# Hybrid transformer block with retention, gated delta heads, cross-attention and feed-forward

A Trainium2 kernel in Tile, and a series of changes to it. Each change is traced through the code, then its result is given.

`dense` streams weight pieces in by DMA, splits each into a high part (ScalarE) and a low part (the engine in `lo_eng`, VectorE at first), and accumulates three matmuls per block in the banks of `acc()` before an evacuation function takes each result. In the gated delta phase `qkv_proj` stores the q, k and v tiles of the heads, two tiles per call, and `gdn_head` builds decay factors, inverts a triangular matrix over the `lv` loop, and then carries a state `S` through four chunks of 128 tokens. Short-lived matmul results go through the four banks of `ws()`, and most head tiles come from `tmp`, which gives a tag two slots. The framework derives all semaphores from which instruction reads and writes which tile. A tile takes its slot at its first write, in code order within its tag, and gives it back after its last access.

## The inputs

The reference program's inputs, by name, type and shape:

~~~text
x: float32 [1, 512, 1024]
c: float32 [1, 1024]
w_ada: float32 [1, 1024, 6144]
b_ada: float32 [1, 6144]
g_norm1: float32 [1, 1024]
w_in: float32 [1, 1024, 11264]
b_branch: float32 [1, 2048]
w_proj_sb: float32 [1, 1024, 1024]
w_proj_ret: float32 [1, 2048, 1024]
w_out: float32 [1, 1024, 1024]
g_norm2: float32 [1, 1024]
w_ffn_in: float32 [1, 1024, 5632]
w_ffn_out: float32 [1, 2816, 1024]
g_final: float32 [1024]
mem_2: float32 [1, 256, 1024]
norm_g_2: float32 [1, 6, 1024]
w_in_2: float32 [1, 1024, 3080]
gdn_conv_w_2: float32 [1, 4, 1536]
gdn_a_log_2: float32 [1, 4]
gdn_dt_bias_2: float32 [1, 4]
gdn_norm_g_2: float32 [1, 128]
cfm_dw_w_2: float32 [1, 31, 512]
cfm_dw_b_2: float32 [1, 512]
cfm_ln_g_2: float32 [1, 512]
cfm_ln_b_2: float32 [1, 512]
w_out_2: float32 [1, 1024, 1024]
mem_norm_g_2: float32 [1, 1024]
xa_w_q_2: float32 [1, 1024, 1024]
xa_w_kv_2: float32 [1, 1024, 2048]
xa_w_o_2: float32 [1, 1024, 1024]
ffn_w_up_2: float32 [1, 1024, 5632]
ffn_conv_w_2: float32 [1, 3, 5632]
ffn_conv_b_2: float32 [1, 5632]
ffn_w_down_2: float32 [1, 2816, 1024]
~~~

## The kernel

This version passes the check below. Parts that the changes do not touch are left out, as marked.

~~~python
from contextlib import ExitStack
import numpy as np
import concourse.bass as bass
import concourse.tile as tile
from concourse import mybir
F32 = mybir.dt.float32
F32R = mybir.dt.float32r
AF = mybir.ActivationFunctionType
ALU = mybir.AluOpType
PSUM = bass.MemoryType.PSUM
T = 512
D = 1024
EPS = 1e-6
SB_SCALE = 64 ** -0.5
_PCOLS = [
    ("c", 8), ("b_ada", 48), ("g1", 8), ("bbr", 16), ("g2", 8), ("gf", 8), ("gmem", 8), ("ng", 48),
    ("gcw", 48), ("gng", 1), ("cw", 124), ("cb", 4), ("lng", 4), ("lnb", 4), ("fcw", 132), ("fcb", 44),
    ("dtb", 4), ("alog", 4),
]
_POFF = {}
_n = 0
for _name, _w in _PCOLS:
    _POFF[_name] = _n
    _n += _w
NPAR = _n
# ... lines 26 to 32 left out
def build(tc, I, out, stop=None, dbg=None):
    with ExitStack() as ctx:
        try:
            _build(ctx, tc, I, out, stop, dbg)
        except Stop:
            pass
def _build(ctx, tc, I, out, stop, dbg):
    nc = tc.nc
    V, A, G, PE, SY = nc.vector, nc.scalar, nc.gpsimd, nc.tensor, nc.sync
    class Phase:
        def __init__(self, name, bufs):
            self.cm = tc.tile_pool(name=name, bufs=bufs, reuse_waits="tile")
            self.pool, self.open = self.cm.__enter__(), True
            ctx.callback(self.close)
        def close(self):
            if self.open:
                self.open = False
                self.cm.__exit__(None, None, None)
    def dump(name, parts):
        if dbg is not None:
            dbg(name, parts)
    def stage(name):
        if stop == name:
            raise Stop()
    if True:
        con = ctx.enter_context(tc.tile_pool(name="con", bufs=1))
        wp = ctx.enter_context(tc.tile_pool(name="wp", bufs=3))
        ap_ = ctx.enter_context(tc.tile_pool(name="ap", bufs=1))
        xp = ctx.enter_context(tc.tile_pool(name="xp", bufs=1))
        dr = ctx.enter_context(tc.tile_pool(name="dr", bufs=1, space=bass.MemoryType.DRAM))
        sm = ctx.enter_context(tc.tile_pool(name="sm", bufs=2))
        pacc = ctx.enter_context(tc.tile_pool(name="pacc", bufs=4, space=PSUM))
        pw = ctx.enter_context(tc.tile_pool(name="pw", bufs=4, space=PSUM))
        def acc():
            return pacc.tile([128, 512], F32, tag="acc", name="acc")
        def ws():
            return pw.tile([128, 512], F32, tag="w", name="w")
        pv = con.tile([128, NPAR], F32, name="pv")
        SY.dma_start(pv, I["pv"])
        idn = con.tile([128, 128], F32, name="idn")
        SY.dma_start(idn, I["cst"][:, 0:128])
        ones = con.tile([128, 128], F32, name="ones")
        G.memset(ones, 1.0)
        mhalf = con.tile([128, 16], F32, name="mhalf")
        G.memset(mhalf, -0.5)
        def par(name, i=0, n=1):
            o = _POFF[name] + i
            return pv[:, o:o + n]
        def f32(t):
            return t.bitcast(F32)
        def atile(j, lo):
            n = f"a{'l' if lo else 'h'}{j}"
            return ap_.tile([128, 512], F32R, tag=n, name=n)
        def xtile(j):
            return xp.tile([128, 512], F32, tag=f"x{j}", name=f"x{j}")
        def split(hi, lo, src, scale=None):
            if scale is None:
                A.activation(hi, src, AF.Copy)
                V.tensor_tensor(lo, src, f32(hi), ALU.subtract)
            else:
                if isinstance(scale, float):
                    A.activation(hi, src, AF.Copy, scale=scale)
                else:
                    A.activation(hi, src, AF.Identity, scale=scale)
                V.scalar_tensor_tensor(lo, src, scale, f32(hi), ALU.mult, ALU.subtract)
        lo_eng = [V]
        def piece(W, c, k0, nk):
            raw = wp.tile([128, 1024], F32, tag="raw", name="raw")
            n = nk * 256
            SY.dma_start(raw[:, :n], W[c, :, k0 * 256:k0 * 256 + n])
            hi = wp.tile([128, 1024], F32R, tag="whi", name="whi")
            lo = wp.tile([128, 1024], F32R, tag="wlo", name="wlo")
            A.activation(hi[:, :n], raw[:, :n], AF.Copy)
            lo_eng[0].tensor_tensor(lo[:, :n], raw[:, :n], f32(hi[:, :n]), ALU.subtract)
            return hi, lo
        def kpieces(kt):
            return [(k0, min(4, kt - k0)) for k0 in range(0, kt, 4)]
        def dense(W, c, acts, evac, k_base=0):
            kt = len(acts)
            n = acts[0][0].shape[-1]
            ps = [acc(), acc()]
            for k0, nk in kpieces(kt):
                hi, lo = piece(W, c, k_base + k0, nk)
                for j in range(2):
                    for k in range(nk):
                        ah, al = acts[k0 + k]
                        wh = hi[:, k * 256 + j * 128:k * 256 + j * 128 + 128]
                        wl = lo[:, k * 256 + j * 128:k * 256 + j * 128 + 128]
                        first, last = k0 + k == 0, k0 + k == kt - 1
                        PE.matmul(ps[j][:, :n], wh, ah, start=first, stop=False)
                        PE.matmul(ps[j][:, :n], wh, al, start=False, stop=False)
                        PE.matmul(ps[j][:, :n], wl, ah, start=False, stop=last)
            for j in range(2):
                evac(j, ps[j][:, :n])
# ... lines 127 to 145 left out
        def mm3(o, lh, ll, rh, rl, start, stop):
            PE.matmul(o, lh, rh, start=start, stop=False)
            PE.matmul(o, lh, rl, start=False, stop=False)
            PE.matmul(o, ll, rh, start=False, stop=stop)
        def tok_sums(sq, nb=4):
            ps = ws()
            for b in range(nb):
                PE.matmul(ps[:, b:b + 1], sq[:, b * 128:b * 128 + 128], ones[:, 0:1], start=True, stop=True)
            return ps
        def inv_sqrt(ps, n, scale, eps=EPS):
            v = sm.tile([128, 16], F32, tag="v", name="v")
            r = sm.tile([128, 16], F32, tag="r", name="r")
            V.tensor_scalar(v[:, :n], ps[:, :n], scale, eps, ALU.mult, ALU.add)
            G.tensor_tensor(r[:, :n], v[:, :n], mhalf[:, :n], ALU.pow)
            return r
        def bcast(col, nb=4):
            ps = ws()
            for b in range(nb):
                PE.matmul(ps[:, b * 128:b * 128 + 128], col[:, b:b + 1].to_broadcast([128, 128]), idn,
                          start=True, stop=True)
            return ps
        class SumSq:
            def __init__(self, pool, tag, n=512):
                self.pool, self.tag, self.n, self.acc = pool, tag, n, None
            def add(self, src, scale=1.0):
                if self.acc is None:
                    self.acc = self.pool.tile([128, self.n], F32, tag=self.tag + "a", name=self.tag + "a", bufs=1)
                    A.activation(self.acc, src, AF.Square, scale=scale)
                else:
                    s = self.pool.tile([128, self.n], F32, tag=self.tag, name=self.tag)
                    A.activation(s, src, AF.Square, scale=scale)
                    V.tensor_tensor(self.acc, self.acc, s, ALU.add)
        csil = con.tile([128, 8], F32, name="csil")
        A.activation(csil, par("c", 0, 8), AF.Tanh, scale=0.5)
        V.scalar_tensor_tensor(csil, csil, 1.0, par("c", 0, 8), ALU.add, ALU.mult)
        V.tensor_scalar(csil, csil, 0.5, None, ALU.mult)
        mod = con.tile([128, 48], F32, name="mod")
        def ada(q, pool):
            a = pool.tile([128, 1024], F32, tag="ada", name="ada", bufs=1)
            for k in range(8):
                w = wp.tile([128, 1024], F32, tag="raw", name="raw")
# ... lines 187 to 189 left out
                else:
                    V.scalar_tensor_tensor(a, w, csil[:, k:k + 1], a, ALU.mult, ALU.add)
            ps = ws()
            for j in range(8):
                PE.matmul(ps[:, j:j + 1], a[:, j * 128:j * 128 + 128], ones[:, 0:1], start=True, stop=True)
            V.tensor_tensor(mod[:, q * 8:q * 8 + 8], ps[:, 0:8], par("b_ada", q * 8, 8), ALU.add)
        sb = Phase("sb", 2)
        p = sb.pool
        xs = [xtile(j) for j in range(8)]
        for j in range(8):
            SY.dma_start(xs[j], I["xT"][j * 128:j * 128 + 128, :])
        neg = p.tile([128, 128], F32, name="neg", bufs=1)
        SY.dma_start(neg, I["cst"][:, 128:256])
        ss = SumSq(p, "rc")
        for j in range(8):
            ss.add(xs[j])
        R = bcast(inv_sqrt(tok_sums(ss.acc), 4, 1.0 / D))
        for j in range(8):
# ... lines 208 to 210 left out
        gs = con.tile([128, 8], F32, name="gs")
# ... lines 212 to 217 left out
        osb = [tuple(p.tile([128, 512], F32R, tag=f"o{s}{j}", name=f"o{s}{j}", bufs=1) for s in "hl")
               for j in range(8)]
        def sb_proj(g):
            def t3(nm):
                return p.tile([128, 512], F32R, tag=nm, name=nm, bufs=3)
            q, k, v = [], [], []
            def ev(dst, nm, scale):
                def f(j, ps):
                    t = (t3(nm + "h"), t3(nm + "l"))
                    split(t[0], t[1], ps, scale)
                    dst.append(t)
                return f
# ... lines 230 to 233 left out
        def sb_attn(g, q, k, v):
            for pr in range(2):
# ... lines 236 to 242 left out
                for u in units:
                    z = ws()
                    for hh, i, off in u:
                        r = slice(64 * hh, 64 * hh + 64)
                        w = (i + 1) * 128
                        mm3(z[:, off:off + w], qh[r, i * 128:i * 128 + 128], ql[r, i * 128:i * 128 + 128],
                            kh[r, 0:w], kl[r, 0:w], True, True)
                        V.tensor_tensor(z[:, off + w - 128:off + w], z[:, off + w - 128:off + w], neg, ALU.add)
                    l = p.tile([128, 512], F32, tag="l", name="l", bufs=3)
# ... lines 252 to 255 left out
                    rc = p.tile([128, 512], F32, tag="rc", name="rc", bufs=2)
                    a = p.tile([128, 512], F32, tag="a", name="a", bufs=5)
                    for hh, i, off in u:
# ... lines 259 to 261 left out
                        a_at[hh, i] = a[:, off:off + w]
                    V.tensor_tensor(rc, z, rc, ALU.subtract)
                    A.activation(a, rc, AF.Exp)
                at = {}
                for u in ([(0, 0, 0)], [(0, 1, 0), (0, 3, 384)], [(1, 0, 0)], [(1, 1, 0), (1, 3, 384)],
                          [(0, 2, 0), (1, 2, 256)]):
                    ps = ws()
                    for hh, j, off in u:
                        for i in range(j, 4):
                            PE.transpose(ps[:, off + (i - j) * 128:off + (i - j) * 128 + 128],
                                         a_at[hh, i][:, j * 128:j * 128 + 128], idn)
                    th = p.tile([128, 512], F32R, tag="ath", name="ath", bufs=5)
                    tl = p.tile([128, 512], F32R, tag="atl", name="atl", bufs=5)
# ... lines 275 to 277 left out
                for hh in range(2):
                    ps = ws()
                    for j in range(4):
                        vh, vl = (t[:, (j % 2) * 256 + pr * 128:(j % 2) * 256 + pr * 128 + 128] for t in v[j // 2])
# ... lines 282 to 295 left out
        for c in range(4):
            gts = []
            def ev_g(j, ps):
                t = p.tile([128, 512], F32, tag="l", name="l", bufs=3)
                A.activation(t, ps, AF.Sigmoid, bias=par("bbr", 2 * c + j))
                gts.append(t)
            def ev_m(j, ps):
                m = mg[2 * c + j] = xtile(2 * c + j)
                V.tensor_tensor(m, ps, gts[j], ALU.mult)
            dense(I["w_in"], 36 + c, h, ev_g)
# ... lines 306 to 311 left out
        cs = p.tile([128, 512], F32, name="cs", bufs=1)
        SY.dma_start(cs, I["rot"][0])
        sn = p.tile([128, 512], F32, name="sn", bufs=1)
        SY.dma_start(sn, I["rot"][1])
        ar = [p.tile([128, 512], F32, name=f"ar{j}", bufs=1) for j in range(8)]
        def rot_evac(dst, nm):
            got = {}
            def f(j, ps):
# ... lines 320 to 322 left out
                for s in range(2):
                    t1 = p.tile([128, 512], F32, tag="t1", name="t1")
                    t2 = p.tile([128, 512], F32, tag="t2", name="t2")
                    V.tensor_tensor(t1, got[0], sn if s else cs, ALU.mult)
                    V.tensor_tensor(t2, got[1], cs if s else sn, ALU.mult)
                    V.tensor_tensor(t1, t1, t2, ALU.add if s else ALU.subtract)
                    t = (p.tile([128, 512], F32R, tag=f"{nm}h{s}", name=f"{nm}h{s}", bufs=1),
                         p.tile([128, 512], F32R, tag=f"{nm}l{s}", name=f"{nm}l{s}", bufs=1))
# ... lines 331 to 333 left out
        for hd in range(4):
            dm = p.tile([128, 512], F32, tag="dm", name="dm")
            SY.dma_start(dm, I["dmask"][hd])
            q, k, v = [], [], {}
            dense(I["w_in"], 12 + hd, h, rot_evac(q, "q"))
            dense(I["w_in"], 16 + hd, h, rot_evac(k, "k"))
            for c in range(2):
                def ev_v(b, ps):
                    t = (p.tile([128, 512], F32R, tag=f"vh{c}{b}", name=f"vh{c}{b}", bufs=1),
                         p.tile([128, 512], F32R, tag=f"vl{c}{b}", name=f"vl{c}{b}", bufs=1))
                    split(t[0], t[1], ps)
                    v[c, b] = t
                dense_tok(I["w_in"], 20 + 2 * hd + c, h, ev_v)
            st = []
            for j in range(4):
                n = 512 - 128 * j
                ps = ws()
                for kk in range(2):
                    mm3(ps[:, :n], k[kk][0][:, j * 128:j * 128 + 128], k[kk][1][:, j * 128:j * 128 + 128],
                        q[kk][0][:, j * 128:512], q[kk][1][:, j * 128:512], kk == 0, kk == 1)
                s = p.tile([128, 512], F32, tag="t1", name="t1")
                V.tensor_tensor(s[:, :n], ps[:, :n], dm[:, :n], ALU.mult)
                t = (p.tile([128, n], F32R, tag=f"sh{j}", name=f"sh{j}", bufs=1),
                     p.tile([128, n], F32R, tag=f"sl{j}", name=f"sl{j}", bufs=1))
                split(t[0], t[1], s[:, :n])
                st.append(t)
            ss = SumSq(p, "t2")
            o = []
            for e in range(4):
                ps = ws()
                for j in range(4):
                    vh, vl = (t[:, (j % 2) * 256 + (e % 2) * 128:(j % 2) * 256 + (e % 2) * 128 + 128]
                              for t in v[e // 2, j // 2])
                    mm3(ps[:, j * 128:512], vh, vl, st[j][0], st[j][1], j == 0, j == 3)
                t = p.tile([128, 512], F32, tag=f"oo{e}", name=f"oo{e}", bufs=1)
                A.activation(t, ps, AF.Copy)
                ss.add(t)
                o.append(t)
            R = bcast(inv_sqrt(tok_sums(ss.acc), 4, 1.0 / 512))
# ... lines 373 to 375 left out
            def ev_gate(j, ps):
                e = len(og)
                sg = p.tile([128, 512], F32, tag="t1", name="t1")
                A.activation(sg, ps, AF.Silu)
                V.tensor_tensor(sg, sg, o[e], ALU.mult)
                t = (p.tile([128, 512], F32R, tag=f"gh{e}", name=f"gh{e}", bufs=1),
                     p.tile([128, 512], F32R, tag=f"gl{e}", name=f"gl{e}", bufs=1))
                split(t[0], t[1], sg)
                og.append(t)
            for c in range(2):
                dense(I["w_in"], 28 + 2 * hd + c, h, ev_gate)
            if hd == 0:
                dump("og0", [f32(t[0]) for t in og])
            for c in range(4):
                def ev_r(j, ps):
                    a = ar[2 * c + j]
                    if hd == 0:
                        A.activation(a, ps, AF.Copy)
                    else:
                        V.tensor_tensor(a, ps, a, ALU.add)
                dense(I["w_proj_ret"], c, og, ev_r, k_base=4 * hd)
        dump("ar", ar)
        stage("ret")
        for c in range(4):
            def ev_b(j, ps):
                m = mg[2 * c + j]
                t = p.tile([128, 512], F32, tag="t1", name="t1")
                A.activation(t, ps, AF.Sigmoid, bias=par("bbr", 8 + 2 * c + j))
                V.tensor_tensor(t, t, ar[2 * c + j], ALU.mult)
                V.tensor_tensor(m, m, t, ALU.add)
# ... lines 406 to 412 left out
        p = ff.pool
        xs = [xtile(j) for j in range(8)]
        for j in range(8):
            SY.dma_start(xs[j], I["xT"][j * 128:j * 128 + 128, :])
        ss = SumSq(p, "sq")
        for c in range(4):
            def ev_x(j, ps):
                x = xs[2 * c + j]
                V.scalar_tensor_tensor(x, ps, mod[:, 16 + 2 * c + j:17 + 2 * c + j], x, ALU.mult, ALU.add)
                ss.add(x)
            dense(I["w_out"], c, ms, ev_x)
        dump("x2", xs)
        stage("x2")
        gs2 = con.tile([128, 8], F32, name="gs2")
        V.scalar_tensor_tensor(gs2, mod[:, 32:40], 1.0, par("g2", 0, 8), ALU.add, ALU.mult)
        R = bcast(inv_sqrt(tok_sums(ss.acc), 4, 1.0 / D))
        h = [(atile(j, 0), atile(j, 1)) for j in range(8)]
        for j in range(8):
            t = p.tile([128, 512], F32, tag="t1", name="t1")
# ... lines 432 to 435 left out
        for c in range(11):
            sgs = []
            def ev_a(j, ps):
                sg = p.tile([128, 512], F32, tag="t1", name="t1")
                A.activation(sg, ps, AF.Silu)
                sgs.append(sg)
            def ev_u(j, ps):
                sg = sgs[j]
                V.tensor_tensor(sg, sg, ps, ALU.mult)
                i = 2 * c + j
                t = (p.tile([128, 512], F32R, tag=f"hh{i}", name=f"hh{i}", bufs=1),
                     p.tile([128, 512], F32R, tag=f"hl{i}", name=f"hl{i}", bufs=1))
                split(t[0], t[1], sg)
                hid.append(t)
            dense(I["w_ffn_in"], c, h, ev_a)
            dense(I["w_ffn_in"], 11 + c, h, ev_u)
        ss = SumSq(p, "sq")
        s2 = SumSq(p, "sr")
        gg = con.tile([128, 8], F32, name="gg")
        V.tensor_tensor(gg, par("gf", 0, 8), par("ng", 0, 8), ALU.mult)
        h = [(atile(j, 0), atile(j, 1)) for j in range(8)]
        for c in range(4):
            def ev_x(j, ps):
                i = 2 * c + j
                x = xs[i]
                V.scalar_tensor_tensor(x, ps, mod[:, 40 + i:41 + i], x, ALU.mult, ALU.add)
                split(h[i][0], h[i][1], x, gg[:, i:i + 1])
                ss.add(x)
                s2.add(x, scale=par("gf", i))
            dense(I["w_ffn_out"], c, hid, ev_x)
        dump("x3", xs)
        p1, p2 = tok_sums(ss.acc), tok_sums(s2.acc)
        r3 = con.tile([128, 4], F32, name="r3")
        r0 = con.tile([128, 4], F32, name="r0")
# ... lines 470 to 476 left out
        R0 = con.tile([128, 512], F32, name="R0")
        A.activation(R0, bcast(r0), AF.Copy)
        R = bcast(r3)
        for j in range(8):
            V.scalar_tensor_tensor(xs[j], xs[j], par("gf", j), R, ALU.mult, ALU.mult)
        dump("xf", xs)
        spill = dr.tile([D, T], F32, name="spill")
# ... lines 484 to 490 left out
        mk = p.tile([128, 9 * 128], F32, name="mk", bufs=1)
        SY.dma_start(mk, I["cst"][:, 256:256 + 9 * 128])
        utri, mcau = mk[:, 0:128], mk[:, 128:256]
        def lvl(i):
            m = mk[:, 256 + i * 128:384 + i * 128]
            return m.unsqueeze(1).to_broadcast([128, 4, 128])
        def c4(t):
            return t.rearrange("p (n c) -> p n c", n=4)
        w8 = p.tile([128, 64], F32, name="w8", bufs=1)
        SY.dma_start(w8, I["w_in_2ab"])
        w8h = p.tile([128, 64], F32R, name="w8h", bufs=1)
        w8l = p.tile([128, 64], F32R, name="w8l", bufs=1)
        split(w8h, w8l, w8)
        ps = acc()
        for k in range(8):
            mm3(ps[:8], w8h[:, k * 8:k * 8 + 8], w8l[:, k * 8:k * 8 + 8], h[k][0], h[k][1], k == 0, k == 7)
        ab = p.tile([8, 512], F32, name="ab", bufs=1)
        V.tensor_tensor(ab, ps[:8], R0[:8], ALU.mult)
        ps = ws()
        for n in range(4):
            PE.transpose(ps[:, n * 8:n * 8 + 8], ab[:, n * 128:n * 128 + 128], idn[:8, :8])
        def s16(nm):
            return p.tile([128, 16], F32, name=nm, bufs=1)
        abv = ps[:, :32].rearrange("p (n s h) -> p s h n", s=2, h=4)
        def hn(t):
            return t.rearrange("p (h n) -> p h n", h=4)
# ... lines 517 to 519 left out
        ea = p.tile([128, 4], F32, name="ea", bufs=1)
# ... lines 521 to 534 left out
        V.tensor_tensor(beta, t1, t2, ALU.mult)
        ps = ws()
        PE.matmul(ps[:, 0:16], utri, gl_, start=True, stop=True)
        PE.matmul(ps[:, 16:32], ones, gl_, start=True, stop=True)
        gc, negc, kd, egl = s16("gc"), s16("negc"), s16("kd"), s16("egl")
        V.tensor_copy(gc, ps[:, 0:16])
        A.activation(egl, ps[:, 16:32], AF.Exp)
        V.tensor_tensor(kd, ps[:, 16:32], gc, ALU.subtract)
        A.activation(kd, kd, AF.Exp)
        A.activation(negc, gc, AF.Exp)
        V.tensor_scalar(negc, negc, -1.0, None, ALU.mult)
        def qkv_proj(grp, store):
            def ev(j, ps):
                i = 2 * grp + j
                hd, b = divmod(i, 3)
                ci = p.tile([128, 515], F32, tag="ci", name="ci")
                G.memset(ci[:, 0:3], 0.0)
                V.tensor_tensor(ci[:, 3:515], ps, R0, ALU.mult)
                y = p.tile([128, 512], F32, tag="cy", name="cy")
                cb = b * 4 + hd
                def tap(k):
                    return par("gcw", k * 12 + cb)
                A.activation(y, ci[:, 3:515], AF.Identity, scale=tap(3))
                for k in range(3):
                    V.scalar_tensor_tensor(y, ci[:, k:k + 512], tap(k), y, ALU.mult, ALU.add)
                t = p.tile([128, 512], F32, tag=f"s{'qkv'[b]}", name="s", bufs=4)
                A.activation(t, y, AF.Tanh, scale=0.5)
                V.scalar_tensor_tensor(t, t, 1.0, y, ALU.add, ALU.mult)
                store[hd, b] = t
            dense(I["w_in_2"], grp, h, ev)
        ogd = {}
        def gdn_head(hd, q, k, v):
            cols = slice(hd * 4, hd * 4 + 4)
            def col(t, n):
                return t[:, hd * 4 + n:hd * 4 + n + 1]
            def tmp(nm, bufs=2):
                return p.tile([128, 512], F32, tag=nm, name=nm, bufs=bufs)
            def tiny(nm):
                return p.tile([128, 8], F32, tag=nm, name=nm)
            ps = ws()
            for s, t in enumerate((q, k)):
                sq = tmp("gsq", 1)
                A.activation(sq, t, AF.Square)
                for n in range(4):
                    PE.matmul(ps[:, s * 4 + n:s * 4 + n + 1], sq[:, n * 128:n * 128 + 128], ones[:, 0:1],
                              start=True, stop=True)
            s2_, r2 = tiny("s2_"), tiny("r2")
            V.tensor_scalar(s2_, ps[:, 0:8], 4 * EPS, None, ALU.add)
# ... lines 583 to 586 left out
            V.tensor_tensor(br[:, :4], beta[:, cols], rk, ALU.mult)
            V.tensor_tensor(br2[:, :4], br[:, :4], rk, ALU.mult)
            V.tensor_tensor(kdr[:, :4], kd[:, cols], rk, ALU.mult)
            gcb = bcast(gc[:, cols])
            dec, qe = tmp("dec"), tmp("qe")
            A.activation(qe, gcb, AF.Exp)
            for n in range(4):
                V.tensor_scalar(dec[:, n * 128:n * 128 + 128], gcb[:, n * 128:n * 128 + 128], col(gc, n), 0.0,
                                ALU.subtract, ALU.min)
            A.activation(dec, dec, AF.Exp)
            G.tensor_tensor(c4(dec), c4(dec), mcau.unsqueeze(1).to_broadcast([128, 4, 128]), ALU.mult)
            G.tensor_tensor(qe, qe, q, ALU.mult)
            kt, vt = ws(), ws()
            for n in range(4):
                sl = slice(n * 128, n * 128 + 128)
                PE.transpose(kt[:, sl], k[:, sl], idn)
                PE.transpose(vt[:, sl], v[:, sl], idn)
            ke, kdt, vr = tmp("ke", 1), tmp("kdt"), tmp("vr", 1)
            for n in range(4):
                sl = slice(n * 128, n * 128 + 128)
                A.activation(ke[:, sl], kt[:, sl], AF.Copy, scale=col(negc, n))
                A.activation(kdt[:, sl], kt[:, sl], AF.Copy, scale=kdr[:, n:n + 1])
                A.activation(vr[:, sl], vt[:, sl], AF.Copy, scale=rv[:, n:n + 1])
            g1, g2 = ws(), ws()
            for n in range(4):
                sl = slice(n * 128, n * 128 + 128)
                PE.matmul(g1[:, sl], k[:, sl], k[:, sl], start=True, stop=True)
                PE.matmul(g2[:, sl], k[:, sl], q[:, sl], start=True, stop=True)
            U, AT = tmp("U"), tmp("AT")
            for n in range(4):
                sl = slice(n * 128, n * 128 + 128)
                V.scalar_tensor_tensor(U[:, sl], g1[:, sl], br2[:, n:n + 1], dec[:, sl], ALU.mult, ALU.mult)
                V.scalar_tensor_tensor(AT[:, sl], g2[:, sl], rk[:, n:n + 1], dec[:, sl], ALU.mult, ALU.mult)
            ib = idn.unsqueeze(1).to_broadcast([128, 4, 128])
            Dm = tmp("Dm")
            G.tensor_tensor(c4(Dm), c4(U), lvl(0), ALU.mult)
            W, Tt = tmp("W"), tmp("Tt")
            V.tensor_tensor(c4(W), ib, c4(Dm), ALU.subtract)
            ps = ws()
            for n in range(4):
                sl = slice(n * 128, n * 128 + 128)
                PE.transpose(ps[:, sl], Dm[:, sl], idn)
            V.tensor_tensor(c4(Tt), ib, c4(ps), ALU.subtract)
            for lv in range(1, 7):
                Dm = tmp("Dm")
                G.tensor_tensor(c4(Dm), c4(U), lvl(lv), ALU.mult)
                ps = ws()
                for n in range(4):
                    sl = slice(n * 128, n * 128 + 128)
                    PE.matmul(ps[:, sl], Dm[:, sl], Tt[:, sl], start=True, stop=True)
                Y = tmp("Y")
                A.activation(Y, ps, AF.Copy)
                if lv < 6:
                    ps = ws()
                    for n in range(4):
                        sl = slice(n * 128, n * 128 + 128)
                        PE.matmul(ps[:, sl], W[:, sl], Y[:, sl], start=True, stop=True)
                    Tn = tmp("Tt")
                    V.tensor_tensor(Tn, Tt, ps, ALU.subtract)
                    Tt = Tn
                ps = ws()
                for n in range(4):
                    sl = slice(n * 128, n * 128 + 128)
                    PE.matmul(ps[:, sl], Y[:, sl], W[:, sl], start=True, stop=True)
                Wn = tmp("W")
                V.tensor_tensor(Wn, W, ps, ALU.subtract)
                W = Wn
            ps, ps2 = ws(), ws()
            for n in range(4):
                sl = slice(n * 128, n * 128 + 128)
                PE.matmul(ps[:, sl], W[:, sl], vr[:, sl], start=True, stop=True)
                PE.matmul(ps2[:, sl], ke[:, sl], W[:, sl], start=True, stop=True)
            u, tk = tmp("u"), tmp("tk")
            for n in range(4):
                sl = slice(n * 128, n * 128 + 128)
                A.activation(u[:, sl], ps[:, sl], AF.Copy, scale=br[:, n:n + 1])
            A.activation(tk, ps2, AF.Copy)
            op = acc()
            S = None
            for n in range(4):
                sl = slice(n * 128, n * 128 + 128)
                if n == 0:
                    vn = u[:, sl]
                else:
                    ps = ws()
                    PE.matmul(ps[:, 0:128], tk[:, sl], S, start=True, stop=True)
                    vn = p.tile([128, 128], F32, tag="vn", name="vn")
                    V.scalar_tensor_tensor(vn, ps[:, 0:128], br[:, n:n + 1], u[:, sl], ALU.mult, ALU.add)
                    PE.matmul(op[:, sl], S, qe[:, sl], start=True, stop=False)
                PE.matmul(op[:, sl], vn, AT[:, sl], start=n == 0, stop=True)
                if n < 3:
                    ps = ws()
                    PE.matmul(ps[:, 0:128], kdt[:, sl], vn, start=True, stop=True)
                    Sn = p.tile([128, 128], F32, tag="S", name="S")
                    if n == 0:
                        V.tensor_copy(Sn, ps[:, 0:128])
                    else:
                        V.scalar_tensor_tensor(Sn, S, col(egl, n), ps[:, 0:128], ALU.mult, ALU.add)
                    S = Sn
            o = xtile(hd)
            A.activation(o, op, AF.Copy)
            sq = tmp("gsq", 1)
            A.activation(sq, o, AF.Square)
            ps = tok_sums(sq)
# ... lines 691 to 696 left out
            V.scalar_tensor_tensor(o, o, par("gng"), bcast(w), ALU.mult, ALU.mult)
            ogd[hd] = o
        store = {}
        for grp in range(6):
            qkv_proj(grp, store)
            for hd in range(4):
                if hd not in ogd and all((hd, b) in store for b in range(3)):
                    gdn_head(hd, *(store[hd, b] for b in range(3)))
        dump("ogd", [ogd[i] for i in range(4)])
        ho = [None] * 8
        def put(j, src):
            ho[j] = (atile(j, 0), atile(j, 1))
            split(ho[j][0], ho[j][1], src, 0.5)
        cwh = p.tile([128, 124], F32, name="cwh", bufs=1)
        V.tensor_scalar(cwh, par("cw", 0, 124), 0.5, None, ALU.mult)
        cv = []
        for c in range(4):
            hold = {}
            def ev(j, ps):
                t = p.tile([128, 512], F32, tag="cy", name="cy")
# ... lines 717 to 720 left out
                th = p.tile([128, 512], F32, tag="ct", name="ct")
                A.activation(th, t, AF.Tanh, scale=0.5)
                ci = p.tile([128, 542], F32, tag="li", name="li", bufs=3)
                G.memset(ci[:, 0:30], 0.0)
                V.scalar_tensor_tensor(ci[:, 30:542], th, 1.0, hold[0], ALU.add, ALU.mult)
                y = xtile(4 + c)
                A.activation(y, ci[:, 30:542], AF.Identity, scale=cwh[:, 30 * 4 + c:30 * 4 + c + 1], bias=par("cb", c))
                for k in range(30):
# ... lines 729 to 731 left out
        for c in range(2):
            def ev(j, ps):
                i = 2 * c + j
                g = p.tile([128, 512], F32, tag="cy", name="cy")
                V.tensor_tensor(g, ps, R0, ALU.mult)
                t = p.tile([128, 512], F32, tag="ct", name="ct")
                A.activation(t, g, AF.Tanh, scale=0.5)
                V.scalar_tensor_tensor(t, t, 1.0, g, ALU.add, ALU.mult)
                V.tensor_tensor(ogd[i], t, ogd[i], ALU.mult)
            dense(I["w_in_2"], 6 + c, h, ev)
        mh = []
        ss = SumSq(p, "msq", 256)
        def mem(j):
            t = p.tile([128, 256], F32, tag="mt", name="mt", bufs=2)
            SY.dma_start(t, I["memT"][j * 128:j * 128 + 128, :])
            return t
        for j in range(8):
            ss.add(mem(j))
        R = bcast(inv_sqrt(tok_sums(ss.acc, 2), 2, 1.0 / D), 2)
        for j in range(8):
# ... lines 752 to 756 left out
        kvd = dr.tile([8, 128, 512], F32, name="kvd")
        for c in range(4):
            kvt = p.tile([128, 512], F32, tag="kvt", name="kvt")
            dense(I["xa_w_kv"], c, mh, lambda j, ps: A.activation(kvt[:, j * 256:j * 256 + 256], ps, AF.Copy))
            SY.dma_start(kvd[c], kvt)
        for c in range(4):
            kvt = p.tile([128, 512], F32, tag="kvt", name="kvt")
            dense_tok(I["xa_w_kv"], 4 + c, mh, lambda b, ps: A.activation(kvt, ps, AF.Copy))
            SY.dma_start(kvd[4 + c], kvt)
        dump("cv", cv)
        sa = p.tile([128, 512], F32, tag="cy", name="cy")
# ... lines 768 to 770 left out
        mu = p.tile([128, 4], F32, name="mu", bufs=1)
        V.tensor_scalar(mu, tok_sums(sa)[:, :4], 1.0 / 512, None, ALU.mult)
        M = bcast(mu)
        ss = SumSq(p, "ct")
        for j in range(4):
            V.tensor_tensor(cv[j], cv[j], M, ALU.subtract)
            ss.add(cv[j])
        R = bcast(inv_sqrt(tok_sums(ss.acc), 4, 1.0 / 512))
        lgh = p.tile([128, 8], F32, name="lgh", bufs=1)
        V.tensor_scalar(lgh, par("lng", 0, 8), 0.5, None, ALU.mult)
        for j in range(4):
            V.tensor_tensor(cv[j], cv[j], R, ALU.mult)
            th = p.tile([128, 512], F32, tag="cy", name="cy")
# ... lines 784 to 786 left out
        for j in range(4):
            put(j, ogd[j])
        for j in range(4):
            put(4 + j, cv[j])
        gd.close()
        km = Phase("km", 2)
        p = km.pool
        xs = [xtile(j) for j in range(8)]
        for j in range(8):
            SY.dma_start(xs[j], spill[j * 128:j * 128 + 128, :])
        ss = SumSq(p, "ct")
        ys = [None] * 8
        for c in range(4):
            def ev(j, ps):
                i = 2 * c + j
                ys[i] = p.tile([128, 512], F32, tag=f"ys{i}", name="ys", bufs=1)
                A.activation(ys[i], ps, AF.Copy)
                ss.add(ys[i])
            dense(I["w_out_2"], c, ho, ev)
        dump("y1", ys)
        def norm_add(ss, ys, gi, s_next, g_next):
            R = bcast(inv_sqrt(tok_sums(ss.acc), 4, 1.0 / D))
            hs = []
            for j in range(8):
                V.scalar_tensor_tensor(ys[j], ys[j], par("ng", gi * 8 + j), R, ALU.mult, ALU.mult)
                V.tensor_tensor(xs[j], xs[j], ys[j], ALU.add)
                t = (atile(j, 0), atile(j, 1))
                split(t[0], t[1], xs[j], par("ng", g_next * 8 + j))
                hs.append(t)
            for j in range(8):
                s_next.add(xs[j])
            return hs
        sn_ = SumSq(p, "ct")
        h = norm_add(ss, ys, 1, sn_, 2)
        r = inv_sqrt(tok_sums(sn_.acc), 4, 1.0 / D)
        V.tensor_scalar(r[:, :4], r[:, :4], 1.0 / 16, None, ALU.mult)
        A.activation(R0, bcast(r), AF.Copy)
        km.close()
        lo_eng[0] = V
# ... lines 826 to 830 left out
        for hd in range(4):
            q = []
            def ev(j, ps):
                t = p.tile([128, 512], F32, tag="t1", name="t1")
                V.tensor_tensor(t, ps, R0, ALU.mult)
                s = (p.tile([128, 512], F32R, tag=f"qh{j}", name="qh"), p.tile([128, 512], F32R, tag=f"ql{j}", name="ql"))
                split(s[0], s[1], t)
                q.append(s)
            dense(I["xa_w_q"], hd, h, ev)
            khl, vhl = ([p.tile([128, 512], F32R, tag=nm + s, name=nm + s) for s in "hl"] for nm in ("xk", "xv"))
            for hl, i in ((khl, hd), (vhl, 4 + hd)):
                raw = p.tile([128, 512], F32, tag="kvr", name="kvr")
                SY.dma_start(raw, kvd[i])
                split(hl[0], hl[1], raw)
            pt = [ws(), ws()]
            pe = []
            for b in range(2):
                ps = ws()
                for t in range(2):
                    tb = 2 * b + t
# ... lines 851 to 854 left out
                mx = sm.tile([128, 2], F32, tag="mx", name="mx")
                V.tensor_reduce(mx, ps.rearrange("p (t m) -> p t m", t=2), mybir.AxisListType.X, ALU.max)
                V.tensor_scalar(mx, mx, -1.0, None, ALU.mult)
                e = p.tile([128, 512], F32, tag="e", name="e")
                sums = sm.tile([128, 2], F32, tag="sums", name="sums")
# ... lines 860 to 868 left out
            for m in range(2):
# ... lines 870 to 872 left out
                s = (p.tile([128, 512], F32R, tag=f"ph{m}", name="ph", bufs=1), p.tile([128, 512], F32R, tag=f"pl{m}", name="pl", bufs=1))
                split(s[0], s[1], pt[m])
                ph.append(s)
            for d in range(2):
                ps = ws()
                for m in range(2):
                    vh, vl = (t[:, m * 256 + d * 128:m * 256 + d * 128 + 128] for t in vhl)
                    mm3(ps, vh, vl, ph[m][0], ph[m][1], m == 0, m == 1)
                i = len(ot)
                s = (p.tile([128, 512], F32R, name=f"oth{i}", bufs=1), p.tile([128, 512], F32R, name=f"otl{i}", bufs=1))
                split(s[0], s[1], ps)
                ot.append(s)
        ss = SumSq(p, "t1")
        for c in range(4):
            def ev(j, ps):
                i = 2 * c + j
                ys[i] = p.tile([128, 512], F32, tag=f"ys{i}", name="ys", bufs=1)
                A.activation(ys[i], ps, AF.Copy)
                ss.add(ys[i])
            dense(I["xa_w_o"], c, ot, ev)
        dump("y2", ys)
        sn_ = SumSq(p, "t1")
        h = norm_add(ss, ys, 3, sn_, 4)
        A.activation(R0, bcast(inv_sqrt(tok_sums(sn_.acc), 4, 1.0 / D)), AF.Copy)
        xa.close()
        dump("h2", xs)
# ... lines 899 to 902 left out
        for c in range(11):
            sgs = []
            def conv(ps, i, nm):
                ci = p.tile([128, 514], F32, tag="ci", name="ci")
                G.memset(ci[:, 0:2], 0.0)
                V.tensor_tensor(ci[:, 2:514], ps, R0, ALU.mult)
                y = p.tile([128, 512], F32, tag=nm, name=nm)
                A.activation(y, ci[:, 2:514], AF.Identity, scale=par("fcw", 88 + i), bias=par("fcb", i))
                for k in range(2):
                    V.scalar_tensor_tensor(y, ci[:, k:k + 512], par("fcw", k * 44 + i), y, ALU.mult, ALU.add)
                return y
            def ev_a(j, ps):
                y = conv(ps, 2 * c + j, "ya")
                A.activation(y, y, AF.Silu)
                sgs.append(y)
            def ev_u(j, ps):
                i = 2 * c + j
                y = conv(ps, 22 + i, "yb")
                V.tensor_tensor(y, y, sgs[j], ALU.mult)
                t = (p.tile([128, 512], F32R, name=f"hh{i}", bufs=1), p.tile([128, 512], F32R, name=f"hl{i}", bufs=1))
                split(t[0], t[1], y)
                hid.append(t)
            dense(I["ffn_w_up"], c, h, ev_a)
            dense(I["ffn_w_up"], 11 + c, h, ev_u)
        ss = SumSq(p, "ya")
        ys = [atile(j, 0).bitcast(F32) for j in range(8)]
        for c in range(4):
            def ev(j, ps):
                i = 2 * c + j
                A.activation(ys[i], ps, AF.Copy)
                ss.add(ys[i])
            dense(I["ffn_w_down"], c, hid, ev)
        R = bcast(inv_sqrt(tok_sums(ss.acc), 4, 1.0 / D))
# ... lines 936 to 956 left out
def _weights(w):
    k, n = w.shape
    return np.ascontiguousarray(
        w.reshape(k // 128, 128, n // 256, 256).transpose(2, 1, 0, 3).reshape(n // 256, 128, k // 128 * 256))
def _layout(inp):
    g = {k: np.asarray(v) for k, v in inp.items()}
    def cols(v):
        return v.reshape(-1, 128).T
    def rep(v):
        return np.broadcast_to(v.reshape(1, -1), (128, v.size))
# ... lines 967 to 982 left out
def kernel(**inputs):
    import concourse.bacc as bacc
    from concourse.bass_utils import run_bass_kernel_spmd
    arrays = _layout(inputs)
    nc = bacc.Bacc("TRN2", target_bir_lowering=False, num_devices=1)
    I = {k: nc.dram_tensor(k, v.shape, mybir.dt.from_np(v.dtype), kind="ExternalInput").ap()
         for k, v in arrays.items()}
    out = nc.dram_tensor("outT", (D, T), F32, kind="ExternalOutput").ap()
    with tile.TileContext(nc) as tc:
        build(tc, I, out)
    r = run_bass_kernel_spmd(nc, [arrays], core_ids=[0])
    return np.ascontiguousarray(r.results[0]["outT"].T).reshape(1, T, D)
~~~

## The check

Each version is built for the chip and then run in the instruction-level simulator with its race detector on. The run must end, and the outputs must be finite and agree with the reference within bounds. A version can fail by a data race (a PSUM bank conflict among them), a semaphore race, a deadlock, NaN or inf, wrong values, a read of memory that it has not written, or a refusal by the build. The simulator fills memory that was never written with NaN and refuses most reads of bytes that still belong to an earlier tile. Tile gives a tile its slot at its first write; tiles of one tag take their slots in the order in which the code first writes them, while other ready work may be reordered; a deadlock over slots is found when the kernel is built.

## Change 1, to the kernel above

~~~diff
--- before.py
+++ after.py
@@ -587,6 +587,7 @@
             V.tensor_tensor(br[:, :4], beta[:, cols], rk, ALU.mult)
             V.tensor_tensor(br2[:, :4], br[:, :4], rk, ALU.mult)
             V.tensor_tensor(kdr[:, :4], kd[:, cols], rk, ALU.mult)
+            yield
             gcb = bcast(gc[:, cols])
             dec, qe = tmp("dec"), tmp("qe")
             A.activation(qe, gcb, AF.Exp)
@@ -596,17 +597,19 @@
             A.activation(dec, dec, AF.Exp)
             G.tensor_tensor(c4(dec), c4(dec), mcau.unsqueeze(1).to_broadcast([128, 4, 128]), ALU.mult)
             G.tensor_tensor(qe, qe, q, ALU.mult)
+            yield
             kt, vt = ws(), ws()
             for n in range(4):
                 sl = slice(n * 128, n * 128 + 128)
                 PE.transpose(kt[:, sl], k[:, sl], idn)
                 PE.transpose(vt[:, sl], v[:, sl], idn)
-            ke, kdt, vr = tmp("ke", 1), tmp("kdt"), tmp("vr", 1)
+            ke, kdt, vr = tmp("ke"), tmp("kdt"), tmp("vr")
             for n in range(4):
                 sl = slice(n * 128, n * 128 + 128)
                 A.activation(ke[:, sl], kt[:, sl], AF.Copy, scale=col(negc, n))
                 A.activation(kdt[:, sl], kt[:, sl], AF.Copy, scale=kdr[:, n:n + 1])
                 A.activation(vr[:, sl], vt[:, sl], AF.Copy, scale=rv[:, n:n + 1])
+            yield
             g1, g2 = ws(), ws()
             for n in range(4):
                 sl = slice(n * 128, n * 128 + 128)
@@ -617,6 +620,7 @@
                 sl = slice(n * 128, n * 128 + 128)
                 V.scalar_tensor_tensor(U[:, sl], g1[:, sl], br2[:, n:n + 1], dec[:, sl], ALU.mult, ALU.mult)
                 V.scalar_tensor_tensor(AT[:, sl], g2[:, sl], rk[:, n:n + 1], dec[:, sl], ALU.mult, ALU.mult)
+            yield
             ib = idn.unsqueeze(1).to_broadcast([128, 4, 128])
             Dm = tmp("Dm")
             G.tensor_tensor(c4(Dm), c4(U), lvl(0), ALU.mult)
@@ -648,9 +652,8 @@
                 for n in range(4):
                     sl = slice(n * 128, n * 128 + 128)
                     PE.matmul(ps[:, sl], Y[:, sl], W[:, sl], start=True, stop=True)
-                Wn = tmp("W")
-                V.tensor_tensor(Wn, W, ps, ALU.subtract)
-                W = Wn
+                V.tensor_tensor(W, W, ps, ALU.subtract)
+            yield
             ps, ps2 = ws(), ws()
             for n in range(4):
                 sl = slice(n * 128, n * 128 + 128)
@@ -661,30 +664,33 @@
                 sl = slice(n * 128, n * 128 + 128)
                 A.activation(u[:, sl], ps[:, sl], AF.Copy, scale=br[:, n:n + 1])
             A.activation(tk, ps2, AF.Copy)
-            op = acc()
+            o = xtile(hd)
             S = None
             for n in range(4):
                 sl = slice(n * 128, n * 128 + 128)
+                op = ws()[:, 0:128]
                 if n == 0:
                     vn = u[:, sl]
                 else:
                     ps = ws()
                     PE.matmul(ps[:, 0:128], tk[:, sl], S, start=True, stop=True)
-                    vn = p.tile([128, 128], F32, tag="vn", name="vn")
+                    vn = p.tile([128, 128], F32, tag="vn", name="vn", bufs=4)
                     V.scalar_tensor_tensor(vn, ps[:, 0:128], br[:, n:n + 1], u[:, sl], ALU.mult, ALU.add)
-                    PE.matmul(op[:, sl], S, qe[:, sl], start=True, stop=False)
-                PE.matmul(op[:, sl], vn, AT[:, sl], start=n == 0, stop=True)
                 if n < 3:
                     ps = ws()
                     PE.matmul(ps[:, 0:128], kdt[:, sl], vn, start=True, stop=True)
-                    Sn = p.tile([128, 128], F32, tag="S", name="S")
+                    Sn = p.tile([128, 128], F32, tag="S", name="S", bufs=4)
                     if n == 0:
                         V.tensor_copy(Sn, ps[:, 0:128])
                     else:
                         V.scalar_tensor_tensor(Sn, S, col(egl, n), ps[:, 0:128], ALU.mult, ALU.add)
+                if n:
+                    PE.matmul(op, S, qe[:, sl], start=True, stop=False)
+                PE.matmul(op, vn, AT[:, sl], start=n == 0, stop=True)
+                A.activation(o[:, sl], op, AF.Copy)
+                if n < 3:
                     S = Sn
-            o = xtile(hd)
-            A.activation(o, op, AF.Copy)
+                yield
             sq = tmp("gsq", 1)
             A.activation(sq, o, AF.Square)
             ps = tok_sums(sq)
@@ -697,11 +703,16 @@
             V.scalar_tensor_tensor(o, o, par("gng"), bcast(w), ALU.mult, ALU.mult)
             ogd[hd] = o
         store = {}
-        for grp in range(6):
-            qkv_proj(grp, store)
-            for hd in range(4):
-                if hd not in ogd and all((hd, b) in store for b in range(3)):
-                    gdn_head(hd, *(store[hd, b] for b in range(3)))
+        def together(*gens):
+            gens = list(gens)
+            while gens:
+                for g in list(gens):
+                    if next(g, 1):
+                        gens.remove(g)
+        for half in range(2):
+            for grp in range(3):
+                qkv_proj(3 * half + grp, store)
+            together(*(gdn_head(hd, *(store[hd, b] for b in range(3))) for hd in (2 * half, 2 * half + 1)))
         dump("ogd", [ogd[i] for i in range(4)])
         ho = [None] * 8
         def put(j, src):
@@ -740,7 +751,7 @@
                 V.tensor_tensor(ogd[i], t, ogd[i], ALU.mult)
             dense(I["w_in_2"], 6 + c, h, ev)
         mh = []
-        ss = SumSq(p, "msq", 256)
+        ss = SumSq(p, "ct", 256)
         def mem(j):
             t = p.tile([128, 256], F32, tag="mt", name="mt", bufs=2)
             SY.dma_start(t, I["memT"][j * 128:j * 128 + 128, :])
~~~

The change turns gdn_head into a generator, runs two heads in alternation through together, updates W in place, gives op a ws() bank per chunk, and resizes or retags several buffers. Two things are to be checked: whether every tag shared by both heads has slots for all tiles live across a yield, and whether each op matmul still reads the old S after Sn is written.

`together` resumes the two heads in turn, and `tmp` gives a tag two slots. Over a yield a head keeps one tile each of `dec`, `qe`, `ke`, `kdt`, `vr`, `U`, `AT`, `W`, `u` and `tk`: `ke` and `vr` lose their single slot, and `V.tensor_tensor(W, W, ps, ALU.subtract)` leaves `W` in one tile. `Dm`, `Tt` and `Y` rotate inside the `lv` loop, which has no yield, and are dead when it ends. `vn` and every `ws()` bank are read out before the next yield. Small factors such as `br` also stay, one per head; `tiny`, which makes such tiles, takes the pool's default, two in the printed `Phase` calls. Tag `S` holds one tile per head over a yield and a third while `Sn` is written, against `bufs=4`. Each of these first writes finds a slot that is free or that earlier code releases.

`Sn` is a separate tile, and the Python name `S` keeps the old one until `S = Sn`. That line stands after `PE.matmul(op, S, qe[:, sl], start=True, stop=False)`. The old tile stays allocated until this matmul, its last reader, is done, so each chunk's output uses the state from before its own update.

Verdict: it passes the check.

Result: the version passed the check.

## Change 2, on top of change 1

~~~diff
--- before.py
+++ after.py
@@ -632,6 +632,7 @@
                 PE.transpose(ps[:, sl], Dm[:, sl], idn)
             V.tensor_tensor(c4(Tt), ib, c4(ps), ALU.subtract)
             for lv in range(1, 7):
+                yield
                 Dm = tmp("Dm")
                 G.tensor_tensor(c4(Dm), c4(U), lvl(lv), ALU.mult)
                 ps = ws()
@@ -640,14 +641,13 @@
                     PE.matmul(ps[:, sl], Dm[:, sl], Tt[:, sl], start=True, stop=True)
                 Y = tmp("Y")
                 A.activation(Y, ps, AF.Copy)
+                yield
                 if lv < 6:
                     ps = ws()
                     for n in range(4):
                         sl = slice(n * 128, n * 128 + 128)
                         PE.matmul(ps[:, sl], W[:, sl], Y[:, sl], start=True, stop=True)
-                    Tn = tmp("Tt")
-                    V.tensor_tensor(Tn, Tt, ps, ALU.subtract)
-                    Tt = Tn
+                    V.tensor_tensor(Tt, Tt, ps, ALU.subtract)
                 ps = ws()
                 for n in range(4):
                     sl = slice(n * 128, n * 128 + 128)
~~~

The change adds two yields to each level of the lv loop, so that the two heads alternate inside it, and updates Tt in place. Two things are to be checked: whether W, Tt and Y never need more than one live tile per head across these yields, and whether the in-place subtract into Tt comes after the matmul of Dm with the old Tt.

Each level writes `Y = tmp("Y")` before the second new yield and reads it in matmuls after that yield. The head's next `Y` is written in a later turn, so a head has one at a time. `W` and `Tt` are allocated once per head before the loop, and `V.tensor_tensor(W, W, ps, ALU.subtract)` and `V.tensor_tensor(Tt, Tt, ps, ALU.subtract)` rewrite them in place. Two heads need two tiles of each tag, and `tmp` gives two slots. Each `Dm` and each `ps` bank is read out in the turn that writes it, so neither is live across a yield.

The old `Tt` is read by four matmuls per level, `PE.matmul(ps[:, sl], Dm[:, sl], Tt[:, sl], start=True, stop=True)`. `A.activation(Y, ps, AF.Copy)` reads all four results, the matmuls of `W` with `Y` read that copy, and the subtract reads their `ps`. This chain of data dependences, which the framework guards with semaphores, puts the subtract behind all four reads. Its input and output are the same elements, so the update is exact.

Verdict: it passes the check.

Result: the version passed the check.

## Change 3, on top of change 2

~~~diff
--- before.py
+++ after.py
@@ -597,7 +597,6 @@
             A.activation(dec, dec, AF.Exp)
             G.tensor_tensor(c4(dec), c4(dec), mcau.unsqueeze(1).to_broadcast([128, 4, 128]), ALU.mult)
             G.tensor_tensor(qe, qe, q, ALU.mult)
-            yield
             kt, vt = ws(), ws()
             for n in range(4):
                 sl = slice(n * 128, n * 128 + 128)
@@ -609,7 +608,6 @@
                 A.activation(ke[:, sl], kt[:, sl], AF.Copy, scale=col(negc, n))
                 A.activation(kdt[:, sl], kt[:, sl], AF.Copy, scale=kdr[:, n:n + 1])
                 A.activation(vr[:, sl], vt[:, sl], AF.Copy, scale=rv[:, n:n + 1])
-            yield
             g1, g2 = ws(), ws()
             for n in range(4):
                 sl = slice(n * 128, n * 128 + 128)
@@ -620,7 +618,6 @@
                 sl = slice(n * 128, n * 128 + 128)
                 V.scalar_tensor_tensor(U[:, sl], g1[:, sl], br2[:, n:n + 1], dec[:, sl], ALU.mult, ALU.mult)
                 V.scalar_tensor_tensor(AT[:, sl], g2[:, sl], rk[:, n:n + 1], dec[:, sl], ALU.mult, ALU.mult)
-            yield
             ib = idn.unsqueeze(1).to_broadcast([128, 4, 128])
             Dm = tmp("Dm")
             G.tensor_tensor(c4(Dm), c4(U), lvl(0), ALU.mult)
~~~

The change removes three yields, so each head is traced from gcb to the first yield of the lv loop in one turn. Two things are to be checked: whether gcb, kt, vt, g1, g2 and ps can pass through the four ws() banks in this order, and whether U, AT, W, Tt and Dm never need a third slot with both heads in progress.

Between the yield after `kdr` and the one that opens level 1, a head first writes `gcb`, `kt`, `vt`, `g1`, `g2` and the `ps` of the transposes, in that order: six tiles for four banks. `gcb` is read into `qe` and `dec` before `kt` is traced. The twelve copies into `ke`, `kdt` and `vr` read `kt` and `vt` before `g1` is traced, and `U` and `AT` read `g1` and `g2` before `ps`. No more than two banks are live at once in code order, so `g2` can take the bank of `gcb` and `ps` that of `kt`. None of those reads needs a later bank, and `Tt` reads `ps` before the yield.

A head writes one `U` and one `AT`, and updates one `W` and one `Tt` in place. Two heads fill the two slots that `tmp` gives; the second pair is traced only after `together` has exhausted the first. Level 0's `Dm` is read by `W` and the transposes, and each later `Dm` by its matmuls, before the next yield. No third slot is needed.

Verdict: it passes the check.

Result: the version passed the check.

## Change 4, on top of change 2

~~~diff
--- before.py
+++ after.py
@@ -674,7 +674,7 @@
                 else:
                     ps = ws()
                     PE.matmul(ps[:, 0:128], tk[:, sl], S, start=True, stop=True)
-                    vn = p.tile([128, 128], F32, tag="vn", name="vn", bufs=4)
+                    vn = p.tile([128, 128], F32, tag="vn", name="vn")
                     V.scalar_tensor_tensor(vn, ps[:, 0:128], br[:, n:n + 1], u[:, sl], ALU.mult, ALU.add)
                 if n < 3:
                     ps = ws()
~~~

The change drops bufs=4 from vn, so that the tag takes the pool's default number of slots for both heads together. Two things are to be checked: whether every read of a vn, the op matmul included, comes before the yield that ends its chunk, and whether a head's next vn can take a slot without waiting on work that depends on that same vn.

In chunk 0 `vn` is a slice of `u`, so a head first writes tiles of tag `vn` in chunks 1, 2 and 3. Each has at most two groups of readers: `PE.matmul(ps[:, 0:128], kdt[:, sl], vn, start=True, stop=True)` when `n < 3`, and `PE.matmul(op, vn, AT[:, sl], start=n == 0, stop=True)`. Both stand above the `yield` that closes the chunk, so no `vn` is live when the other head resumes.

The tiles of the tag are first written alternately, head 0 then head 1, and every reader of one precedes the first write of the next. Those readers need `kdt`, `AT`, and a `ws()` bank. A chunk writes at most three such banks, `ps`, `ps` and `op`, out of four, and each is read out in its chunk. A head's next `vn` does depend on the old one, through `Sn` and then `S`, but the old one's matmuls need no later `vn`. The dependence runs forward only, so even one slot would be handed on in order.

Verdict: it passes the check.

Result: the version passed the check.

## Change 5, on top of change 2

~~~diff
--- before.py
+++ after.py
@@ -679,7 +679,7 @@
                 if n < 3:
                     ps = ws()
                     PE.matmul(ps[:, 0:128], kdt[:, sl], vn, start=True, stop=True)
-                    Sn = p.tile([128, 128], F32, tag="S", name="S", bufs=4)
+                    Sn = p.tile([128, 128], F32, tag="S", name="S")
                     if n == 0:
                         V.tensor_copy(Sn, ps[:, 0:128])
                     else:
~~~

The change drops bufs=4 from Sn, so that tag S takes the pool's default number of slots for both heads together. Two things are to be checked: whether Sn can get a slot while its own writer reads S and the other head's S is live, and whether S stays intact for the op matmul that follows the write of Sn.

Without `bufs=`, `Sn` takes the pool's default, two slots as in the printed `Phase` calls. In chunk 0 head 0 writes its state with `V.tensor_copy(Sn, ps[:, 0:128])` and yields, and head 1 does the same. Both slots are held by tiles that chunk 1 reads. Head 0 resumes and reaches `V.scalar_tensor_tensor(Sn, S, col(egl, n), ps[:, 0:128], ALU.mult, ALU.add)`, the first write of a third tile. Head 0's old tile is released only after this instruction has read it as `S`. Head 1's tile is released only after head 1's own chunk 1 update has read it, and that update first writes a fourth tile, behind head 0's in code order. With no slot free, each update waits for a slot and each slot waits for an update.

`Sn` is a separate tile and the name `S` moves only at `S = Sn`, below `PE.matmul(op, S, qe[:, sl], start=True, stop=False)`. The old state is therefore intact for that matmul, which only holds its slot longer. Values are not at fault; the slots of tag `S` are.

Verdict: it deadlocks.

Result: the version deadlocked.

~~~text
DeadlockException: Deadlock detected!
Tile mt_11978 (needed by I-11979, InstDMACopy from kernel.py::757) is waiting for a slot of tag 'mt' (without tag= or offset=, a tile's tag is its name) of pool 'gd' (bufs=2); all of that tag's slots are held by mt_11968, mt_11973.
Tile x0_12685 (needed by I-12693, InstDMACopy from kernel.py::807) is waiting for a slot of tag 'x0' (without tag= or offset=, a tile's tag is its name) of pool 'xp' (bufs=1); all of that tag's slots are held by x0_10427.
Tile x1_12686 (needed by I-12694, InstDMACopy from kernel.py::807) is waiting for a slot of tag 'x1' (without tag= or offset=, a tile's tag is its name) of pool 'xp' (bufs=1); all of that tag's slots are held by x1_10452.
[cut]
~~~
